# A change to a kernel

A Trainium2 kernel in raw Bass. Each change is traced through the code before it is run; then its result is given, and at the end why.

## The inputs

From the reference program:

~~~python
D_MODEL = 1024
BATCH = 1
SEQ = 256
DEPTH = 2
CHUNK = 64
HEAD_DIM = 64
A_HEADS = 8
A_WIDTH = A_HEADS * HEAD_DIM
A_LEFT_CHUNKS = 8
A_BAND = (A_LEFT_CHUNKS + 1) * CHUNK
REL_CLIP = 256
POOL_WINDOWS = (2, 4, 8, 16)
POOL_GROUPS = 4
POOL_GROUP_DIM = 128
B_WIDTH = POOL_GROUPS * POOL_GROUP_DIM
C_HEADS = 4
C_QK_WIDTH = C_HEADS * 2 * HEAD_DIM
C_V_DIM = 2 * HEAD_DIM
C_WIDTH = C_HEADS * C_V_DIM
Q_BLOCK = 128
ROPE_THETA = 500000.0
ROPE_DIM = HEAD_DIM // 4
N_BRANCH = 3
IN_SIZES = [A_WIDTH] * 3 + [B_WIDTH] + [C_QK_WIDTH] * 2 + [C_WIDTH] + [D_MODEL] * N_BRANCH
D_IN = sum(IN_SIZES)
N_EXPERTS = 64
TOP_K = 8
N_GROUPS = 8
TOPK_GROUPS = 4
EXPERT_DIM = 256
ROUTED_SCALE = 2.5
DISPATCH_BLOCK = 128
DN_ALPHA = (2 * DEPTH) ** 0.25
DN_BETA = (8 * DEPTH) ** -0.25
LN_EPS = 1e-5
RMS_EPS = 1e-5
kernel_name = "hybrid_chunk_causal_moe_trunk"
_drawn_inputs = setup_inputs
def setup_inputs(seed: int = 0) -> dict:
    key = jax.random.key(seed)
    ks = jax.random.split(key, 24)
    L, D, E, F = DEPTH, D_MODEL, N_EXPERTS, EXPERT_DIM
    def nrm(k, shape, scale):
        return jax.random.normal(k, shape, jnp.float32) * scale
    return {
        "x": nrm(ks[0], (BATCH, SEQ, D), 1.0),
        "w_in": nrm(ks[1], (L, D, D_IN), D ** -0.5),
        "rel_bias": nrm(ks[2], (L, A_HEADS, 2 * REL_CLIP + 1), 0.2),
        "pool_w": nrm(ks[3], (L, POOL_GROUPS, POOL_GROUP_DIM, POOL_GROUP_DIM), POOL_GROUP_DIM ** -0.5),
        "pool_scale": 1.0 + nrm(ks[4], (L, B_WIDTH), 0.05),
        "lambda_q1": nrm(ks[5], (L, HEAD_DIM), 0.1),
        "lambda_k1": nrm(ks[6], (L, HEAD_DIM), 0.1),
        "lambda_q2": nrm(ks[7], (L, HEAD_DIM), 0.1),
        "lambda_k2": nrm(ks[8], (L, HEAD_DIM), 0.1),
        "subln_g": 1.0 + nrm(ks[9], (L, C_V_DIM), 0.05),
        "w_branch_a": nrm(ks[10], (L, A_WIDTH, D), A_WIDTH ** -0.5),
        "w_branch_b": nrm(ks[11], (L, B_WIDTH, D), B_WIDTH ** -0.5),
        "w_branch_c": nrm(ks[12], (L, C_WIDTH, D), C_WIDTH ** -0.5),
        "w_out": nrm(ks[13], (L, D, D), D ** -0.5 * DN_BETA),
        "ln1_g": 1.0 + nrm(ks[14], (L, D), 0.05),
        "ln1_b": nrm(ks[15], (L, D), 0.02),
        "router_w": nrm(ks[16], (L, D, E), D ** -0.5),
        "router_bias": nrm(ks[17], (L, E), 0.01),
        "expert_w_gate_up": nrm(ks[18], (L, E, D, 2 * F), D ** -0.5),
        "expert_w_down": nrm(ks[19], (L, E, F, D), F ** -0.5 * DN_BETA),
        "shared_w_gate_up": nrm(ks[20], (L, D, 2 * F), D ** -0.5),
        "shared_w_down": nrm(ks[21], (L, F, D), F ** -0.5 * DN_BETA),
        "ln2_g": 1.0 + nrm(ks[22], (L, D), 0.05),
        "ln2_b": nrm(ks[23], (L, D), 0.02),
    }
def setup_inputs(seed=0):
    import zlib
    import numpy as np
    out = dict(_drawn_inputs(seed))
    spreads = {}
    factors = {}
    for name, (base, spread) in spreads.items():
        noise = np.random.default_rng([zlib.crc32(name.encode()), seed]).standard_normal(out[name].shape)
        drawn = base * np.exp(spread * noise) if base else spread * noise
        out[name] = __import__('jax').numpy.asarray(drawn.astype(out[name].dtype))
    for name, factor in factors.items():
        out[name] = (out[name] * factor).astype(out[name].dtype)
    return out
~~~

## The kernel

This version passes the check below. Parts that the changes do not touch are left out, as marked.

~~~python
from collections import namedtuple
from contextlib import ExitStack
import concourse.bass as bass
from concourse import mybir
F32 = mybir.dt.float32
F32R = mybir.dt.float32r
BF16 = mybir.dt.bfloat16
I32 = mybir.dt.int32
ALU = mybir.AluOpType
ACT = mybir.ActivationFunctionType
AX = mybir.AxisListType.X
P = 128
D = 1024
KD = D // P
S = 256
TT = S // P
L = 2
# ... lines 18 to 25 left out
USED = 56
WIDE = 3
WIDE_GROUPS = 8
ROUNDS = -(-S // USED)
GROUPS = 8
TOPK_GROUPS = 4
ROUTED_SCALE = 2.5
ALPHA = (2 * L) ** 0.25
# ... lines 34 to 37 left out
POOL_WINDOWS = (2, 4, 8, 16)
ROPE_THETA = 500000.0
ROPE_DIM = 16
ROPE_ROWS = CHUNK + ROPE_DIM
# ... lines 42 to 48 stand in the diff
            ("ga", 3584), ("ga", 4096), ("gb", 4608), ("gb", 5120), ("gc", 5632), ("gc", 6144)]
BLOCKS = ([("z", b) for b in range(9)] + [("branch", 0)] + [("z", 9), ("z", 10), ("branch", 1)]
          + [("z", 11), ("z", 12), ("branch", 2), ("out", 0), ("out", 1), ("shared_up", 0), ("shared_down", 0)])
NB = len(BLOCKS)
WBUFS = 3
# ... lines 54 to 59 left out
    after = {
        6: sc(0) + sc(1), 8: tr(0) + tr(1) + sc(2) + sc(3),
        10: [("pv", 0, 0), ("pv", 1, 0)] + tr(2) + tr(3),
        12: [("pv", 2, 0), ("pv", 3, 0)] + sc(4) + sc(5), 14: tr(4) + tr(5) + sc(6) + sc(7),
        16: [("pv", 4, 0), ("pv", 5, 0)] + tr(6) + tr(7),
        17: [("pv", 6, 0), ("pv", 7, 0)] + [("branch", 0, j) for j in range(4)], 18: [("pool", 0, 0), ("pool", 1, 0)],
# ... lines 66 to 78 left out
def rotation():
    uses = [0] * RING
    at = {}
    for l in range(L):
        for n, task in enumerate(PLAN):
            if n < FIRST_WIDE:
                b = n % 4 if l == 0 else (0, 1, 0, 1, 2, 3)[n]
            elif n < LAST_WIDE:
# ... lines 87 to 120 left out
def gathers_in(step, width, following):
    if following is None:
# ... lines 123 to 128 left out
def build(nc, x, w_in, rel_bias, pool_w, pool_scale, lambda_q1, lambda_k1, lambda_q2, lambda_k2, subln_g,
# ... lines 130 to 132 left out
    with ExitStack() as ctx:
        def sb(name, shape, dt=F32):
            return ctx.enter_context(nc.sbuf_tensor(name, shape, dt))
        def sem(name):
            return ctx.enter_context(nc.semaphore(name))
        ring_w = sb("ring_w", [P, 2, 4096])
        x_tok = sb("x_tok", [P, TT, D])
        cst = sb("cst", [P, CONST_COLS - P])
        pool_w_sb = sb("pool_w_sb", [P, KW, P])
        pool_s_sb = sb("pool_s_sb", [P, L, KW])
        subln_sb = sb("subln_sb", [P, L])
        router_sb = sb("router_sb", [P, KD, NE])
        rbias_sb = sb("rbias_sb", [P, L, NE])
# ... lines 146 to 148 left out
        eps = sb("eps", [P, 2])
        nlam = sb("nlam", [P, L])
        lam_sum = sb("lam_sum", [P, L, 2])
        neg_max = sb("neg_max", [P, 2, 4])
        sums = sb("sums", [P, 2, 4])
        recips = sb("recips", [P, 2, 4])
        stats = sb("stats", [P, 2, 6])
# ... lines 156 to 162 stand in the diff
        wsum = sb("wsum", [P, TT])
        count_f = sb("count_f", [P, 1])
        over = sb("over", [P, ROUNDS - 1])
        count_i = sb("count_i", [P, L], I32)
        slot_of = sb("slot_of", [P, TT, ROUNDS * NE + 4])
# ... lines 168 to 172 left out
        y_lo = sb("y_lo", [P, D], F32R)
# ... lines 174 to 183 left out
        dn_a = place("dn_a", 32 * KB, [P, 2, KF, D])
# ... lines 185 to 190 left out
        dn_c = place("dn_c", 0, [P, 2, KF, D])
# ... lines 192 to 195 left out
        top = place("top", 10 * KB, [P, TT * GROUPS, 8])
        beats = place("beats", 10 * KB + 512, [P, TT, GROUPS, GROUPS])
        ties = place("ties", 11 * KB, [P, TT, GROUPS, GROUPS])
# ... lines 199 to 202 left out
        def view(at, *shape, dt=F32):
# ... lines 204 to 212 left out
            elif len(shape) == 3:
# ... lines 214 to 216 left out
        dn_b = view(8192, 2, KF, D)
# ... lines 218 to 221 left out
        xe_even, ln_gb = place("xe_even", 0, [P, KD, XE]), place("ln_gb", 0, [P, 2, D])
        xe_t = [xe_even[:], view(16384, KD, XE)]
        y_hi = nc.alloc_sbuf_tensor_at("y_hi", [P, D], F32R, offset=arena_at + 4 * 19072)
# ... lines 225 to 237 left out
        unread = view(0, 1, D)[:, 0, :]
        squares, rms = view(7168, KW, S), view(8192, KW, S)
        lam_in = view(12288, L, 4, CHUNK)
# ... lines 241 to 243 left out
        y_hi_of, y_lo_of = [[nc.alloc_sbuf_tensor_at(f"y{n}_{part}", [P, KW, S], F32R, offset=arena_at + 4 * at[i])
                             for n, at in zip("abc", part_at)] for i, part in enumerate(("hi", "lo"))]
        banks = [ctx.enter_context(nc.psum_tensor(f"bank{n}", [P, 512], F32)) for n in range(8)]
        acc = [[banks[2 * t + h] for h in range(2)] for t in range(TT)]
# ... lines 248 to 251 left out
        def const(name):
            a, b = CONST[name]
            return cst[:, a:b]
        ident = const("ident")
# ... lines 256 to 288 left out
        yc_ready = sem("yc_ready")
        merged_ready = sem("merged_ready")
        merged_hi_ready = sem("merged_hi_ready")
        merged_lo_ready = sem("merged_lo_ready")
# ... lines 293 to 299 stand in the diff
        std_ready = sem("std_ready")
        ln_done = sem("ln_done")
        normed = sem("normed")
        sel_ready = sem("sel_ready")
# ... lines 304 to 322 left out
        gate_s_ready = sem("gate_s_ready")
        onehot_t_ready = sem("onehot_t_ready")
        y_done = sem("y_done")
        y_hi_ready = sem("y_hi_ready")
# ... lines 327 to 332 stand in the diff
            return (l * NT + INDEX[task], *BANK_AT[l, task])
        def bank(l, task):
            return banks[(4 + at(l, task)[1]) % 8]
        def wait_task(eng, l, task):
# ... lines 337 to 342 left out
        def more_rounds(eng, l):
            eng.wait_ge(count_ready, l + 1)
            more = eng.value_load(count_i[0:1, l:l + 1], min_val=0, max_val=ROUNDS - 1)
            return eng.snap(more).with_bounds(min_val=0, max_val=ROUNDS - 1)
# ... lines 347 to 355 left out
        def chunk_part(buffers, n):
            part = buffers[n % WBUFS][:]
            return part if CHUNKS[n][0] == "z" else part.rearrange("p (k a) n -> p k (a n)", k=KW)
# ... lines 359 to 372 left out
        def norm_std(act, l, which, t):
            act.wait_ge(var_ready, TT * (2 * l + which) + t + 1)
            nc.scalar.activation(std[:, t:t + 1], mean_var[:, t, 1:2], ACT.Sqrt,
                                 bias=eps[:, 0:1]).then_inc(std_ready, 1)
        def load_ln(eng, l, which):
            g, b = ((ln1_g, ln1_b), (ln2_g, ln2_b))[which]
# ... lines 379 to 390 left out
        def _(sp):
            sp.dma_start(cst[:, 0:P], consts[:, 0:P]).then_inc(x_in[0], 16)
            for t in range(TT):
                sp.dma_start(x_tok[:, t, :], x[0, P * t:P * t + P, :]).then_inc(x_in[t], 16)
            def load_block(l, n):
                kind, b = BLOCKS[n]
                slot, before = n % 2, n - 2
                bl = l if before >= 0 else l - 1
                before %= NB
                if bl >= 0:
                    if BLOCKS[before][0] in ("z", "branch", "out"):
                        sp.wait_ge(w_lo_ready, NC * bl + CHUNK_AT[*BLOCKS[before], 1] + 1)
                    elif BLOCKS[before][0] == "shared_up":
# ... lines 404 to 414 left out
                elif kind == "branch":
                    dst = ring_w[:, slot, :].rearrange("p (k n) -> p k n", k=KW)
                    src = (w_branch_a, w_branch_b, w_branch_c)[b][l].rearrange("(k p) n -> p k n", p=P)
                elif kind == "out":
# ... lines 419 to 445 left out
            def load_consts():
                sp.dma_start(cst[:, P:], consts[:, P:CONST["before"][0]]).then_inc(const_in, 16)
                sp.dma_start(before_in, consts[:, CONST["before"][0]:]).then_inc(const_in, 16)
# ... lines 449 to 467 left out
            for l in range(L):
# ... lines 469 to 488 left out
                sp.wait_ge(h_ready, 2 * TT * (l + 1))
# ... lines 490 to 511 left out
            for t in range(TT):
                for h in range(2):
                    cols = slice(512 * h, 512 * h + 512)
                    sp.wait_ge(normed, 2 * TT * (L - 1) + 2 * t + h + 1)
                    sp.dma_start(out[0, P * t:P * t + P, cols], x_tok[:, t, cols]).then_inc(out_done, 16)
            sp.wait_ge(out_done, 16 * 2 * TT)
        @block.gpsimd
        def _(pool):
            for l in range(L):
                pool.wait_ge(bias_in, 16 * (l + 1))
                pool.memset(bias_rev[0:CHUNK, :, 0:CHUNK], NEG).then_inc(bias_masked, 1)
                for task in PLAN:
# ... lines 524 to 528 left out
                    W = P * (qt + 1)
                    p = probs[i % 2][:, :, 0:W]
                    pool.wait_ge(recip_ready, g + 1)
                    scale = recips[:, i % 2, :].unsqueeze(2).to_broadcast([P, 4, W])
# ... lines 533 to 535 left out
                    else:
                        ins.then_inc(scaled, 1)
                        pool.wait_ge(scaled, l * 4 + i - 3)
                        pool.tensor_tensor(p[:, 0::2, :], p[:, 0::2, :], p[:, 1::2, :], ALU.add).then_inc(probs_ready, 1)
        @block.scalar
        def _(act):
# ... lines 542 to 560 left out
            for l in range(L):
                for task in PLAN:
# ... lines 563 to 573 left out
                    elif kind == "xt" and j < 3:
# ... lines 575 to 582 left out
                        if j:
                            nc.scalar.copy(xg_hi[:, j - 1],
                                           x_tok[:, j - 1, :].rearrange("p (q k) -> p k q", k=KD)).then_inc(xg_hi_ready, 1)
# ... lines 586 to 600 left out
                    elif kind == "scores" and j == 1:
                        g, W = l * UNITS + i, P * (unit(i)[1] + 1)
                        act.wait_ge(max_ready, g + 1)
                        for m in range(4):
                            p = probs[i % 2][:, m, 0:W]
                            ins = nc.scalar.activation(p, p, ACT.Exp, bias=neg_max[:, i % 2, m:m + 1],
                                                       accum_out=sums[:, i % 2, m:m + 1])
# ... lines 608 to 615 left out
                    elif kind == "rms":
                        wait_task(act, l, task)
                        free(nc.scalar.activation(rms[:, 2 * i:2 * i + 2, :], b[:].rearrange("p (c n) -> p c n", c=2),
                                                  ACT.Sqrt, bias=eps[:, 1:2], scale=1.0 / P), l, task)
                    elif kind == "router":
                        wait_task(act, l, task)
                        free(nc.scalar.activation(score[:], b[:, 0:TT * NE].rearrange("p (t e) -> p t e", t=TT),
                                                  ACT.Exp, scale=-1.0), l, task)
                        act.wait_ge(shared_up_done, 2 * l + 1)
                        nc.scalar.activation(sh_silu[:, :, P:S], acc[1][0][:, 0:2 * P].rearrange("p (c n) -> p c n", c=2),
                                             ACT.Silu).then_inc(sh_silu_ready, 1)
                    elif kind == "pv" and unit(i)[0] == 0:
# ... lines 628 to 653 left out
                if l + 1 < L:
                    load_params(act, l + 1)
                def gather_out(g, q):
                    ks = gathers(g.width)[q]
                    cols = 2 * g.width * USED
                    act.wait_ge(gathered, g.base + q + 1)
                    nc.scalar.copy(xe_t[g.half][:, ks[0]:ks[-1] + 1, 0:cols],
                                   bank_gather[q % 2][:, 0:len(ks) * cols].rearrange("p (c n) -> p c n", c=len(ks))
                                   ).then_inc(xe_ready, 1)
                def pair_step(n, odd, step=0, width=2, following=None, last=False):
                    bank_up, bank_other = (bank_even, bank_odd)[::-1 if odd else 1]
                    if last and odd and l + 1 < L:
# ... lines 666 to 668 left out
                    if last and not odd and l + 1 < L:
# ... lines 670 to 695 left out
                if l + 1 < L:
                    load_bias(act, l + 1)
                norm_std(act, l, 1, 0)
                if l + 1 < L:
                    for j in range(2):
                        x_high(l + 1, j)
# ... lines 702 to 717 stand in the diff
            steps = [0]
            def step(ins):
                ins.then_inc(dve_step, 1)
                steps[0] += 1
# ... lines 722 to 725 left out
            def setup():
# ... lines 727 to 729 left out
                v.tensor_copy(ones_b[:], const("ones")).then_inc(setup_done, 1)
                v.tensor_copy(picks[:, :, :, 4:6], const("token").unsqueeze(2).unsqueeze(3).to_broadcast([P, TT, WIDE, 2])
                              ).then_inc(setup_done, 1)
                v.memset(eps[:, 0:1], LN_EPS).then_inc(setup_done, 1)
                v.memset(slot_of[:, :, ROUNDS * NE:], -float(S)).then_inc(setup_done, 1)
                v.memset(eps[:, 1:2], RMS_EPS).then_inc(setup_done, 1)
# ... lines 736 to 752 left out
            def lambda_sums():
                dve.wait_ge(small_in, 16 * 7 * L)
                for l in range(L):
                    step(v.tensor_tensor(lam_in[:, l, 0::2, :], lam_in[:, l, 0::2, :], lam_in[:, l, 1::2, :], ALU.mult))
                    step(v.tensor_scalar(subln_sb[:, l:l + 1], subln_sb[:, l:l + 1], 1.0 - lambda_init[l], None, ALU.mult))
                settle()
                for l in range(L):
                    ins = v.tensor_reduce(lam_sum[:, l, :], lam_in[:, l, 0::2, :], AX, ALU.add)
                    if l < L - 1:
                        step(ins)
                ins.then_inc(lam_ready, 1)
            def lambdas():
# ... lines 765 to 767 left out
                for l in range(L):
                    step(v.tensor_scalar(nlam[:, l:l + 1], nlam[:, l:l + 1], -lambda_init[l], None, ALU.add))
            def x_low(l, j):
                task = ("xt", 0, j)
                dve.wait_ge(x_hi_ready, 4 * l + j + 1)
# ... lines 773 to 786 stand in the diff
                    settle()
                    v.bn_aggr(mean_var[:, t, :], stats[:].rearrange("p a b -> p (a b)")).then_inc(var_ready, 1)
            def norm_apply(l, which, t):
                    k = 2 * l + which
                    row = x_tok[:, t, :]
# ... lines 792 to 804 stand in the diff
                        if h == 0:
                            dve.wait_ge(std_ready, TT * k + t + 1)
                            step(v.reciprocal(rstd[:, t:t + 1], std[:, t:t + 1]))
                        settle()
                        v.scalar_tensor_tensor(out=row[:, cols], in0=row[:, cols], scalar=rstd[:, t:t + 1],
                                               in1=ln_gb[:, 1, cols], op0=ALU.mult, op1=ALU.add
                                               ).then_inc(normed if which else ln_done, 1)
            def rope(l, i):
                dve.wait_ge(swapped_in, 16 * 5 * (2 * l + i + 1))
                raw, swapped = (qc_t, kc_t)[i][0:ROPE_ROWS], pooled[0:ROPE_ROWS]
                sin, cos = [const(name)[0:ROPE_ROWS].unsqueeze(1).to_broadcast([ROPE_ROWS, KW, S]) for name in ("sin", "cos")]
                step(v.tensor_tensor(swapped, swapped, sin, ALU.mult))
                step(v.tensor_tensor(raw, raw, cos, ALU.mult))
                settle()
                v.tensor_tensor(raw, raw, swapped, ALU.add).then_inc(rope_ready, 1)
            def pool_windows(l):
# ... lines 821 to 824 left out
                for level in range(4):
                    n = 1 << level
                    g = slice(level, KW)
                    step(v.tensor_tensor(dst[:, g, n:], src[:, g, n:], src[:, g, :S - n], ALU.add))
# ... lines 829 to 831 left out
                for g, w in enumerate(POOL_WINDOWS):
                    s = (mixed, pooled)[g % 2]
                    ramp = const("ramp")[:, 16 * g:16 * g + 16]
                    step(v.tensor_tensor(s[:, g, 0:16], s[:, g, 0:16], ramp, ALU.mult))
                settle()
                for g, w in enumerate(POOL_WINDOWS):
                    s = (mixed, pooled)[g % 2]
                    ins = v.scalar_tensor_tensor(out=mixed[:, g, :], in0=s[:, g, :], scalar=1.0 / w, in1=ub_t[:, g, :],
                                                 op0=ALU.mult, op1=ALU.subtract)
# ... lines 841 to 843 left out
            def shared_hidden(l, t):
                dve.wait_ge(sh_silu_ready, 2 * l + t + 1)
                tokens = slice(P * t, P * t + P)
                v.tensor_tensor(sh_t[:, :, tokens], sh_silu[:, :, tokens],
                                acc[t][1][:, 0:2 * P].rearrange("p (c n) -> p c n", c=2), ALU.mult).then_inc(sh_ready, 1)
            def route(l):
                wait_evac(dve, l, ("router", 0, 0))
                step(v.tensor_scalar(score[:], score[:], 1.0, None, ALU.add))
# ... lines 852 to 854 left out
                step(v.tensor_tensor(choice[:], score[:], rbias_sb[:, l, :].unsqueeze(1).to_broadcast([P, TT, NE]),
                                     ALU.add))
                settle()
                for t in range(TT):
                    for g in range(GROUPS):
                        step(v.max(top[:, t * GROUPS + g, :], choice[:, t, 8 * g:8 * g + 8]))
                settle()
                step(v.tensor_tensor(group_s[:].rearrange("p t g -> p (t g)"), top[:, :, 0], top[:, :, 1], ALU.add))
                settle()
                one = group_s[:].unsqueeze(3).to_broadcast([P, TT, GROUPS, GROUPS])
                other = group_s[:].unsqueeze(2).to_broadcast([P, TT, GROUPS, GROUPS])
                earlier = const("earlier").unsqueeze(1).to_broadcast([P, TT, GROUPS * GROUPS])
# ... lines 867 to 870 left out
                step(v.tensor_tensor(flat, flat, earlier, ALU.mult))
                settle()
                step(v.tensor_tensor(beats[:], beats[:], ties[:], ALU.add))
                settle()
                step(v.tensor_reduce(group_r[:], beats[:], AX, ALU.add))
                settle()
                step(v.tensor_scalar(group_r[:], group_r[:], TOPK_GROUPS - 0.5, NEG, ALU.is_gt, ALU.mult))
                settle()
                by_group = choice[:].rearrange("p t (g e) -> p (t g) e", g=GROUPS)
                out_of = group_r[:].rearrange("p t g -> p (t g)").unsqueeze(2).to_broadcast([P, TT * GROUPS, 8])
                step(v.tensor_tensor(by_group, by_group, out_of, ALU.add))
# ... lines 882 to 919 left out
            def later_rounds(l):
                wait_evac(dve, l, ("rank", 0, 0))
                step(v.tensor_tensor(over[:], count_f[:, 0:1].to_broadcast([P, ROUNDS - 1]), const("rounds"), ALU.is_gt))
# ... lines 923 to 925 left out
                v.tensor_scalar(count_i[:, l:l + 1], count_f[:], 0.0, None, ALU.add).then_inc(count_ready, 1)
# ... lines 927 to 942 left out
            for l in range(L):
                for task in PLAN:
# ... lines 945 to 964 left out
                    elif kind == "scores":
                        branch, qt, g = unit(i)
                        W = P * (qt + 1)
# ... lines 968 to 970 left out
                        if branch == 0:
# ... lines 972 to 974 left out
                            add = bias_rev[:, m:m + 3:2, 0:W][:, :, ::-1]
                        else:
                            add = const("mask")[:, S - W:S].unsqueeze(1).to_broadcast([P, 2, W])
# ... lines 978 to 996 left out
                    elif kind == "pv":
# ... lines 998 to 1007 left out
                        if i == 7:
                            for k in range(4, 8):
                                wait_evac(dve, l, ("pv", k, 0))
                            v.tensor_tensor(squares, yc_t, yc_t, ALU.mult).then_inc(squares_ready, 1)
# ... lines 1012 to 1018 left out
                    elif kind == "rms":
# ... lines 1020 to 1023 left out
                        v.scalar_tensor_tensor(out=y, in0=y, scalar=subln_sb[:, l:l + 1], in1=r, op0=ALU.mult,
                                               op1=ALU.mult).then_inc(yc_ready, 1)
                    elif kind == "branch":
# ... lines 1027 to 1033 left out
                        else:
                            add = pooled[:, 2 * (j % 2):2 * (j % 2) + 2, :]
# ... lines 1036 to 1083 left out
                def picked(g, behind, col, gate_col, width):
                    dve.wait_ge(slots_turned, g.m + 1)
                    if behind is not None:
                        dve.wait_ge(onehot_t_ready, behind)
                    got = bank_picks[:, 0:6 * g.width].rearrange("p (u n) -> p u n", u=g.width)
                    for e in range(2):
                        rows = slice(SLOTS * e, SLOTS * e + SLOTS)
                        v.tensor_reduce(gate_s[rows, 0:g.width], got[rows, :, 2 * e:2 * e + 2], AX,
                                        ALU.add).then_inc(gate_s_ready, 1)
# ... lines 1093 to 1095 left out
                def pair_step(n, g, odd, step, combined_before, last=False):
# ... lines 1097 to 1099 left out
                    v.scalar_tensor_tensor(out=hid[:], in0=hid[:], scalar=gate_s[:, step:step + 1], in1=bank_up[:, FE:2 * FE],
                                           op0=ALU.mult, op1=ALU.mult).then_inc(hid_ready, 1)
                    dve.wait_ge(hid_turned, n + 1)
                    v.tensor_copy(hid_t[:], bank_up[:, 0:FE].rearrange("p (k n) -> p k n", k=KF)).then_inc(hid_t_ready, 1)
                    if combined_before is not None:
                        dve.wait_ge(combined, combined_before)
                    v.tensor_scalar(onehot_t[:], const("tokens"), token_s[:, step:step + 1], None, ALU.is_equal).then_inc(onehot_t_ready, 1)
                    if last and l + 1 < L:
                        split_low(l + 1, 2)
                    for h in range(2):
# ... lines 1110 to 1112 left out
                        part = slice(512 * h, 512 * h + 512)
                        v.tensor_tensor(y_lo[:, part], (bank_other, bank_up)[h][:], y_hi[:, part].bitcast(F32),
# ... lines 1115 to 1139 left out
                for u in range(2):
                    n = 2 * start - 2 + u
                    pair_step(n, double(start - HALVES, l, 3, 1), u, u, n - l, last=u == 1)
                    if u == 0 and l + 1 < L:
# ... lines 1144 to 1155 stand in the diff
                if l + 1 < L:
                    for j in range(2):
                        x_low(l + 1, j)
                norm_apply(l, 1, 1)
        @block.tensor
        def _(pe):
            mm = nc.tensor.matmul
# ... lines 1163 to 1170 left out
            def route_tile(l, t):
                for k in range(KD):
                    if k % KW == 0:
                        wait_evac(pe, l, ("xt", 1, 2 * t + k // KW))
                    ins = mm(bank(l, ("router", 0, 0))[:, NE * t:NE * t + NE], x_t[:, k, P * t:P * t + P],
                             router_sb[:, k, :], start=(k == 0), stop=(k == KD - 1))
                return ins
            def shared_up(half, t):
                weights = slot_of_block(BLOCK_OF["shared_up", 0], KD)
                tokens = slice(P * t, P * t + P)
                for c in range(2):
                    col = FE * half + P * c
                    for k in range(KD):
                        ins = mm(acc[t][half][:, P * c:P * c + P], weights[:, k, col:col + P],
                                 x_t[:, k, tokens], start=(k == 0), stop=(k == KD - 1))
                return ins
            def first_tile(l, u, t):
                n = CHUNK_AT["z", 0, u]
                tokens = slice(P * t, P * t + P)
# ... lines 1190 to 1192 left out
                for a, w in ((0, 0), (0, 1), (1, 0)) if l else ((0, 0), (1, 0), (0, 1)):
                    for k in range(KD):
# ... lines 1195 to 1205 left out
                        ins = mm(b[:, S * t:S * t + S], (x_hi, x_lo)[a][:, k, tokens], chunk_part((w_hi, w_lo)[w], n)[:, k, :],
                                 start=(k == 0 and a + w == 0), stop=(k == KD - 1 and (w if l == 0 else a) == 1))
                return ins
            def keep_warm(b, n, lhs, rhs):
                for _ in range(n):
                    mm(b[:, 0:rhs.shape[1]], lhs, rhs, start=True, stop=True)
            def ahead(l, u, half, passes):
                n = CHUNK_AT["z", 0, u]
                b = bank(l, ("z", u, 0))
                for a, w in passes:
                    for k in range(KW * half, KW * half + KW):
                        mm(b[:, 0:S], (x_hi, x_lo)[a][:, k, 0:P], chunk_part((w_hi, w_lo)[w], n)[:, k, :],
                           start=(k == 0 and a + w == 0), stop=(k == KD - 1 and a == 1))
            start = shorts = 0
            for l in range(L):
                for task in PLAN:
                    kind, i, j = task
                    if task == ("xt", 1, 0):
                        for wide in WIDE_LAST:
                            wait_evac(pe, l, wide)
                        for h in range(2):
                            for part, t in ((0, 0), (0, 1), (1, 0), (1, 1)) if h == 0 else ((0, 0), (1, 0), (0, 1), (1, 1)):
                                n = CHUNK_AT["out", h, part]
# ... lines 1229 to 1231 left out
                                for kk in range(KW):
                                    k = KW * part + kk
                                    if t == h == kk % 2 == 0:
                                        pe.wait_ge(merged_lo_ready, 4 * l + k // 2 + 1)
                                    for a, w in ((0, 0), (0, 1), (1, 0)):
                                        ins = mm(acc[t][h][:], (merged_hi, merged_lo)[a][:, k, P * t:P * t + P],
                                                 w_parts[w][:, kk, :], start=(k == 0 and a + w == 0),
                                                 stop=(k == KD - 1 and a == 1))
                                if part == 1:
                                    ins.then_inc(h_ready, 1)
                                elif h == 0 and t == 1:
# ... lines 1243 to 1245 left out
                    if kind == "xt":
                        t = j // 2
                        if (l, i, j) == (0, 0, 0):
# ... lines 1249 to 1255 stand in the diff
                            pe.wait_ge(*((ln_done, TT * l + t + 1) if i else (normed, 4 * (l - 1) + j + 1)))
                        for c in range(4):
                            k = 4 * (j % 2) + c
                            block = x_tok[:, t, k::KD] if i else x_tok[:, t, P * k:P * k + P]
                            ins = nc.tensor.transpose(b[:, P * c:P * c + P], block, ident)
                    elif kind == "z" and i < 2:
                        if (l, i) == (0, 0):
                            keep_warm(b, 4, hid[:, 0:P], hid[:])
                        for t in range(TT) if l == 0 else (1,):
                            ins = first_tile(l, i, t)
                    elif kind == "z":
# ... lines 1267 to 1270 left out
                        for c in range(2):
                            cols = slice(P * c, P * c + P)
                            for k in range(KD):
                                for a, w in ((0, 0), (0, 1), (1, 0)):
                                    wk, xk = (hi, lo)[a][:, k, :], (x_hi, x_lo)[w][:, k, :]
                                    if by_token:
                                        lhs, rhs = (x_hi, x_lo)[a][:, k, cols], (hi, lo)[w][:, k, :]
                                    else:
                                        lhs, rhs = wk[:, cols], xk
                                    ins = mm(b[:, S * c:S * c + S], lhs, rhs, start=(k == 0 and a + w == 0),
                                             stop=(k == KD - 1 and a == 1))
                    elif kind == "scores":
                        branch, qt, g = unit(i)
                        W = P * (qt + 1)
# ... lines 1285 to 1290 left out
                        for m in range(2):
                            ins = mm(b[:, W * m:W * m + W], q_t[branch][rows, 2 * g + m, P * qt:P * qt + P],
                                     k_t[branch][rows, 2 * g + m, 0:W], start=True, stop=True)
                    elif kind == "turn":
# ... lines 1295 to 1297 left out
                        for n, m in enumerate(maps):
                            for kt in range(qt + 1):
                                c = P * (n * (qt + 1) + kt)
                                ins = nc.tensor.transpose(b[:, c:c + P], probs[i % 2][:, m, P * kt:P * kt + P], ident)
                    elif kind == "pv":
# ... lines 1303 to 1309 left out
                        for m in range(4 if branch == 0 else 2):
                            for kt in range(qt + 1):
# ... lines 1312 to 1317 left out
                                ins = mm(o, val, probs_t[i % 2][:, m, kt, :], start=(kt == 0), stop=(kt == qt))
                    elif kind == "pool":
                        pe.wait_ge(mixed_ready, l + 1)
                        pe.wait_ge(params_in, 32 * (l + 1))
                        for c in range(2):
                            g = 2 * i + c
                            ins = mm(b[:, S * c:S * c + S], pool_w_sb[:, g, :], mixed[:, g, :], start=True, stop=True)
                    elif kind == "rms":
# ... lines 1326 to 1328 left out
                        for c in range(2):
                            ins = mm(b[:, S * c:S * c + S], const("ones"), squares[:, 2 * i + c, :], start=True, stop=True)
                    elif kind == "branch":
# ... lines 1332 to 1340 left out
                        for c in range(2):
                            cols = slice(P * (2 * (j % 2) + c), P * (2 * (j % 2) + c) + P)
# ... lines 1343 to 1384 left out
                def gather(g, q):
# ... lines 1386 to 1389 left out
                    cols = 2 * g.width * USED
# ... lines 1391 to 1405 left out
                def down_shared(t, h):
                    n = BLOCK_OF["shared_down", 0]
                    pe.wait_ge(sh_ready, 2 * l + t + 1)
                    for k in range(KF):
                        ins = mm(acc[t][h][:], sh_t[:, k, P * t:P * t + P],
                                 ring_w[:, n % 2, D * k + 512 * h:D * k + 512 * h + 512],
                                 start=(k == 0), stop=(k == KF - 1))
                    return ins
                def combine(half):
                    for t in range(TT):
                        for part in (y_hi, y_lo):
                            ins = mm(acc[t][half][:], onehot_t[:, P * t:P * t + P], part[:, 512 * half:512 * half + 512],
                                     start=False, stop=True, skip_group_check=True)
                    return ins
                def pair_step(n, g, odd, step, slot, loads, following=None, first=False):
# ... lines 1421 to 1425 left out
                    for k in range(KD):
# ... lines 1427 to 1430 left out
                        for e in range(2):
                            c = USED * (2 * step + e)
                            ins = mm(bank_up[SLOTS * e:SLOTS * e + USED, :], xe_t[g.half][:, k, c:c + USED],
# ... lines 1434 to 1444 left out
                    for k in range(KF):
                        ins = nc.tensor.transpose(bank_up[:, P * k:P * k + P], hid[:, k::KF], ident)
# ... lines 1447 to 1454 left out
                    for h in range(2):
                        for k in range(KF):
                            for e in range(2):
                                ins = mm((bank_other, bank_up)[h][SLOTS * e:SLOTS * e + SLOTS, :],
# ... lines 1459 to 1494 left out
                pe.wait_ge(onehot_t_ready, 2 * start)
                pe.wait_ge(y_ready, 4 * start - 1)
                for t in range(TT):
# ... lines 1498 to 1511 stand in the diff
    def put(name, value):
        a, b = CONST[name]
        c[:, a:b] = value
    p = np.arange(P)
    half = ROPE_DIM // 2
    inv = np.float32(ROPE_THETA) ** (-np.arange(0, ROPE_DIM, 2, dtype=np.float32) / np.float32(ROPE_DIM))
    ang = np.arange(S, dtype=np.float32)[:, None] * inv[None, :].astype(np.float32)
    cos, sin = np.ones((P, S), np.float32), np.zeros((P, S), np.float32)
    for base in (0, CHUNK):
        for n in range(half):
            for at in (base + n, base + half + n):
                cos[at], sin[at] = np.cos(ang[:, n]), np.sin(ang[:, n])
            sin[base + n] = -np.sin(ang[:, n])
    put("cos", cos)
    put("sin", sin)
    put("ident", np.eye(P, dtype=np.float32))
    mask = np.zeros((P, S), np.float32)
    mask[:CHUNK, S - CHUNK:] = NEG
    put("mask", mask)
    put("iota", np.where(np.arange(SLOTS) < USED, np.arange(SLOTS), 2.0 * S)[None, :])
    put("rounds", USED * np.arange(1.0, ROUNDS)[None, :])
    g = np.arange(GROUPS)
# ... lines 1534 to 1539 stand in the diff
    put("ramp", np.concatenate([w / np.minimum(t + 1, w) for w in POOL_WINDOWS]).astype(np.float32)[None, :])
    return c
_INS = ["x", "w_in", "rel_bias", "pool_w", "pool_scale", "lambda_q1", "lambda_k1", "lambda_q2", "lambda_k2",
        "subln_g", "w_branch_a", "w_branch_b", "w_branch_c", "w_out", "ln1_g", "ln1_b", "router_w", "router_bias",
        "expert_w_gate_up", "expert_w_down", "shared_w_gate_up", "shared_w_down", "ln2_g", "ln2_b"]
def kernel(**inputs):
# ... lines 1546 to 1551 left out
    for name in _INS:
        a = _np.ascontiguousarray(inputs[name])
        arrays[f"in_{name}"] = a
        args.append(nc.dram_tensor(f"in_{name}", a.shape, _mybir.dt.from_np(a.dtype), kind="ExternalInput").ap())
    table = _constants()
    arrays["in_consts"] = table
    args.append(nc.dram_tensor("in_consts", table.shape, _mybir.dt.from_np(table.dtype), kind="ExternalInput").ap())
    args.append([0.8 - 0.6 * float(_np.exp(-0.3 * l)) for l in range(L)])
    args.append(nc.dram_tensor("out_0", (1, S, D), _mybir.dt.float32, kind="ExternalOutput").ap())
# ... lines 1561 to 1563 left out
~~~

## The check

Each version is built for the chip and then run in the instruction-level simulator with its race detector on. The run must end, and the outputs must be finite and agree with the reference within bounds. A version can fail by a data race, a semaphore race, a deadlock, NaN or inf, wrong values, a read of memory that it has not written, or a refusal by the build. The simulator fills memory that was never written with NaN and refuses most reads of bytes that still belong to an earlier tile.

## Change 1, to the kernel above

~~~diff
--- before.py
+++ after.py
@@ -42,7 +42,7 @@
 CONST = {}
 CONST_COLS = 0
 for _name, _width in (("ident", P), ("cos", S), ("sin", S), ("mask", S), ("iota", SLOTS),
-                      ("earlier", GROUPS * GROUPS), ("ones", P), ("ramp", 4 * 16), ("rounds", ROUNDS - 1), ("token", TT), ("tokens", S), ("before", P)):
+                      ("earlier", GROUPS * GROUPS), ("ones", P), ("alpha", P), ("ramp", 4 * 16), ("rounds", ROUNDS - 1), ("token", TT), ("tokens", S), ("before", P)):
     CONST[_name] = (CONST_COLS, CONST_COLS + _width)
     CONST_COLS += _width
 Z_BLOCKS = [("va", 1024), ("qa", 0), ("ka", 512), ("qc", 2048), ("kc", 2560), ("vc", 3072), ("ub", 1536),
@@ -156,7 +156,7 @@
         mean_var = sb("mean_var", [P, TT, 2])
         std = sb("std", [P, TT])
         rstd = sb("rstd", [P, TT])
-        moments = sb("moments", [P, 4])
+        moments = sb("moments", [P, 8])
         sel_b = sb("sel_b", [P, TT, NE], BF16)
         group_s = sb("group_s", [P, TT, GROUPS])
         group_r = sb("group_r", [P, TT, GROUPS])
@@ -293,7 +293,6 @@
         out_chunk_done = sem("out_chunk_done")
         h_ready = sem("h_ready")
         var_ready = sem("var_ready")
-        summed = sem("summed")
         sum_ready = sem("sum_ready")
         mean_ready = sem("mean_ready")
         squares_summed = sem("squares_summed")
@@ -327,6 +326,7 @@
         y_ready = sem("y_ready")
         combined = sem("combined")
         acc_done = sem("acc_done")
+        sum_done = sem("sum_done")
         dve_step = sem("dve_step")
         loads_cleared = sem("loads_cleared")
         def at(l, task):
@@ -702,16 +702,24 @@
                 if l + 1 < L:
                     norm_std(act, l, 1, 1)
                 else:
-                    row = x_tok[:, 1, :]
-                    act.wait_ge(summed, 2)
-                    nc.scalar.activation(unread, row, ACT.Identity, accum_out=moments[:, 0:1]).then_inc(sum_ready, 1)
-                    act.wait_ge(sum_ready, 1)
-                    nc.scalar.activation(moments[:, 1:2], moments[:, 0:1], ACT.Identity, scale=-1.0 / D).then_inc(mean_ready, 1)
+                    for h in range(2):
+                        act.wait_ge(sum_done, 2 * l + h + 1)
+                        nc.scalar.activation(unread[:, 512 * h:512 * h + 512], acc[1][h][:], ACT.Identity,
+                                             accum_out=moments[:, 2 + h:3 + h]).then_inc(sum_ready, 1)
+                    act.wait_ge(sum_ready, 2)
+                    nc.scalar.activation(moments[:, 0:1], moments[:, 2:3], ACT.Identity, scale=-1.0 / D).then_inc(mean_ready, 1)
                     act.wait_ge(mean_ready, 1)
-                    nc.scalar.activation(unread, row, ACT.Square, bias=moments[:, 1:2],
-                                         accum_out=moments[:, 2:3]).then_inc(squares_summed, 1)
-                    act.wait_ge(squares_summed, 1)
-                    nc.scalar.activation(std[:, 1:2], moments[:, 2:3], ACT.Sqrt, bias=eps[:, 0:1],
+                    nc.scalar.activation(moments[:, 1:2], moments[:, 3:4], ACT.Identity, scale=-1.0 / D,
+                                         bias=moments[:, 0:1]).then_inc(mean_ready, 1)
+                    act.wait_ge(mean_ready, 2)
+                    for h in range(2):
+                        nc.scalar.activation(unread[:, 512 * h:512 * h + 512], acc[1][h][:], ACT.Square, bias=moments[:, 1:2],
+                                             accum_out=moments[:, 4 + h:5 + h]).then_inc(squares_summed, 1)
+                    act.wait_ge(squares_summed, 2)
+                    nc.scalar.activation(moments[:, 6:7], moments[:, 4:5], ACT.Identity, scale=1.0 / D,
+                                         bias=eps[:, 0:1]).then_inc(squares_summed, 1)
+                    act.wait_ge(squares_summed, 3)
+                    nc.scalar.activation(std[:, 1:2], moments[:, 5:6], ACT.Sqrt, bias=moments[:, 6:7],
                                          scale=1.0 / D).then_inc(std_ready, 1)
         @block.vector
         def _(dve):
@@ -773,14 +781,20 @@
                 free(v.tensor_tensor(x_tile(x_lo, j), bank(l, task)[:].rearrange("p (c n) -> p c n", c=4),
                                      x_tile(x_hi, j).bitcast(F32), ALU.subtract), l, task)
             def residual(l, which, t, h):
-                dve.wait_ge(acc_done if which else h_ready, 2 * TT * l + TT * h + t + 1)
+                if which:
+                    dve.wait_ge(acc_done, 2 * l + h + 1)
+                else:
+                    dve.wait_ge(h_ready, 2 * TT * l + TT * h + t + 1)
                 part = x_tok[:, t, 512 * h:512 * h + 512]
                 step(v.scalar_tensor_tensor(out=part, in0=part, scalar=ALPHA, in1=acc[t][h][:],
                                             op0=ALU.mult, op1=ALU.add))
             def norm_stats(l, which, t):
                     for h in range(2):
                         part = x_tok[:, t, 512 * h:512 * h + 512]
-                        if not (which == 1 and t == h == 0):
+                        if which == t == 1:
+                            part = acc[1][h][:]
+                            dve.wait_ge(sum_done, 2 * l + h + 1)
+                        elif not (which == 1 and t == h == 0):
                             residual(l, which, t, h)
                         settle()
                         step(v.bn_stats(stats[:, h, :], part))
@@ -792,13 +806,12 @@
                     dve.wait_ge(ln_in, 32 * (k + 1))
                     by_act = (l, which, t) == (L - 1, 1, 1)
                     if by_act:
-                        dve.wait_ge(mean_ready, 1)
-                        dve.wait_ge(squares_summed, 1)
+                        dve.wait_ge(mean_ready, 2)
                     else:
                         dve.wait_ge(var_ready, TT * k + t + 1)
                     for h in range(1 + which):
                         cols = slice(512 * h, 512 * h + 512) if which else slice(0, D)
-                        step(v.scalar_tensor_tensor(out=row[:, cols], in0=row[:, cols],
+                        step(v.scalar_tensor_tensor(out=row[:, cols], in0=acc[1][h][:] if which == t == 1 else row[:, cols],
                                                     scalar=moments[:, 1:2] if by_act else mean_var[:, t, 0:1],
                                                     in1=ln_gb[:, 0, cols], op0=ALU.add if by_act else ALU.subtract,
                                                     op1=ALU.mult))
@@ -1144,12 +1157,6 @@
                         for c in range(2):
                             split_low(l + 1, c)
                 norm_stats(l, 1, 0)
-                if l == L - 1:
-                    for h in range(2):
-                        dve.wait_ge(acc_done, 2 * TT * l + TT * h + 2)
-                        part = x_tok[:, 1, 512 * h:512 * h + 512]
-                        v.scalar_tensor_tensor(out=part, in0=part, scalar=ALPHA, in1=acc[1][h][:],
-                                               op0=ALU.mult, op1=ALU.add).then_inc(summed, 1)
                 norm_apply(l, 1, 0)
                 if l + 1 < L:
                     norm_stats(l, 1, 1)
@@ -1249,7 +1256,7 @@
                             pe.wait_ge(hid_clear, 1)
                             keep_warm(b, 4, hid[:, 0:P], hid[:])
                         elif (i, j) == (0, 0):
-                            keep_warm(b, 4, ident, cst[:, P:P + 512])
+                            keep_warm(b, 2, ident, cst[:, P:P + 512])
                         if i == 0 and l == 0:
                             pe.wait_ge(x_in[t], 32 if t == 0 else 16)
                         else:
@@ -1498,14 +1505,18 @@
                     for part in (y_hi, y_lo):
                         ins = mm(acc[t][0][:], onehot_t[:, P * t:P * t + P], part[:, 0:512],
                                  start=False, stop=True, skip_group_check=True)
-                    ins.then_inc(acc_done, 1)
+                    if t == 0:
+                        ins.then_inc(acc_done, 1)
                 for part, ready in ((y_hi, y_hi_ready), (y_lo, y_ready)):
                     pe.wait_ge(ready, 4 * start)
                     for t in range(TT):
                         ins = mm(acc[t][1][:], onehot_t[:, P * t:P * t + P], part[:, 512:1024],
                                  start=False, stop=True, skip_group_check=True)
-                        if part is y_lo:
+                        if part is y_lo and t == 0:
                             ins.then_inc(acc_done, 1)
+                for h in range(2):
+                    mm(acc[1][h][:], const("alpha"), x_tok[:, 1, 512 * h:512 * h + 512],
+                       start=False, stop=True, skip_group_check=True).then_inc(sum_done, 1)
 def _constants():
     import numpy as np
     c = np.zeros((P, CONST_COLS), np.float32)
@@ -1534,6 +1545,7 @@
     put("earlier", (g[None, :] < g[:, None]).astype(np.float32).reshape(1, -1))
     put("before", (p[:, None] < p[None, :]).astype(np.float32))
     put("ones", 1.0)
+    put("alpha", ALPHA * np.eye(P, dtype=np.float32))
     put("token", 1.0 + p[:, None] + P * np.arange(TT)[None, :])
     put("tokens", 1.0 + np.arange(S)[None, :])
     t = np.arange(16)
~~~

### Trace

1. The diff, in order.
- `CONST` gains `("alpha", P)` after "ones", so `cst` grows by 128 columns (512 bytes per partition).
- `moments` goes from 4 to 8 columns (16 bytes).
- `summed` is deleted and `sum_done` is added.
- ACT's last-layer statistics for token tile 1 now read `acc[1][h]` in halves.
- `residual` waits on `acc_done` with count `2 * l + h + 1`.
- `norm_stats` takes `part = acc[1][h][:]` for `which == t == 1`.
- `norm_apply` waits `mean_ready` 2, drops the `squares_summed` wait, and reads `acc[1][h]`.
- DVE's last-layer residual block for tile 1 goes.
- `keep_warm` at `(i, j) == (0, 0)` runs 2 matmuls in place of 4.
- PE increments `acc_done` for t == 0 only, then adds `const("alpha")` times `x_tok[:, 1, ...]` into `acc[1][h]` and increments `sum_done`.
- `_constants` fills "alpha" with `ALPHA * np.eye(P)`.

2. Is "alpha" in memory before PE reads it? It stands before "before" in `CONST`, so the load `cst[:, P:], consts[:, P:CONST["before"][0]]` carries it. `cst` has `CONST_COLS - P` columns, and the last P belong to "before", which goes to `before_in`; the sizes still agree. "ones" and "ident" come from the same table, and "ones" shares the alpha transfer. The first alpha matmul follows a whole layer whose rms matmuls use `const("ones")`; PE's own wait on `const_in` is left out, but that chain needs the transfer. `keep_warm` reads `cst[:, P:P + 512]`, which is cos and sin, untouched. Growth is 528 bytes, and the total cannot be formed.

3. Arithmetic of the new matmul. alpha is diagonal, so its transpose is itself, and `lhsT.T @ rhs` gives ALPHA times the row. The output is [128, 512] fp32, one bank: bank 2 for h=0 and bank 3 for h=1. `start=False` adds onto the sums that `down_shared` opened with `start=(k == 0)` and `combine` extended. The Trainium skill's PSUM page says that a matmul without the first flag adds where the bit is set, and those columns were all written. Both operands are F32 in SBUF.

4. Does PE read the right `x_tok`? It must hold the LN1 output. PE's transposes for `xt` with i=1, t=1 wait `ln_done` at `TT * l + t + 1`, earlier in PE's order. Nothing printed alters tile 1 between that and `norm_apply(l, 1, 1)`, since the residual call for tile 1 is skipped. ALPHA is now applied once, by PE.

5. Counts of `acc_done`. Per layer there are two increments: t=0 in half 0, and `y_lo` with t=0 in half 1. For l=0 the waits are 1 and 2; for l=1, 3 and 4. All are reachable, with PE completing in order. `residual(l, 1, 0, 0)` is called from a left-out line and uses the same function. Another waiter on `acc_done` in left-out lines cannot be seen.

6. Counts of `sum_done`: l=0 gives 1, 2; l=1 gives 3, 4. DVE waits 1, 2 in `norm_stats(0, 1, 1)`; ACT waits 3, 4 in the last layer. PE does not need either reader to issue the two matmuls, so no cycle arises. While ACT or DVE reads bank 2 after the first, PE writes bank 3, a different bank. DVE's residual of tile 0 reads banks 0 and 1.

7. ACT's chain. Two Identity passes accumulate s0 and s1 into columns 2 and 3, `sum_ready` reaches 2, then the wait for 2. Column 0 = -s0/D, wait `mean_ready` 1, column 1 = -s1/D + column 0, wait 2: minus the mean. The Squares accumulate into columns 4 and 5, wait 2; column 6 = q0/D + eps, wait 3; std = sqrt(q1/D + column 6). Every read follows a wait for its writer. `unread` halves are disjoint in one pass, and the second pass follows `sum_ready` 2.

8. May `unread` overwrite live bytes? The old guard was `summed` 2. The new one, `sum_done` 3, comes after every combine on PE, which closes PE's readers of the arena. DVE's last `y_lo` writes lie behind `y_ready`, which PE waited for. This closes on what is printed.

9. Layer 0, tile 1: `bn_stats` reads banks 2 and 3 directly, a legal VectorE read. `scalar_tensor_tensor` has one PSUM tensor and one SBUF tensor, within the one-PSUM-input limit. Its write to `x_tok` comes after `sum_done` 2, so PE's alpha read is over. When does PE reuse banks 2 and 3? Layer 1's first tasks take rotation values 0 to 3, which map to banks 4 to 7. `xt` j=2 and j=3 wait `normed` 3 and 4, signalled after the `acc[1]` reads. Wide tasks come later in PE's order, hence behind them.

10. Layer 1, `norm_apply(1, 1, 1)`. DVE's write of `x_tok[:, 1]` was formerly held by `squares_summed` because ACT read that row. ACT no longer reads it, and `mean_ready` 2 implies `sum_done` 4, so PE's read is done too. The column read, `moments[:, 1:2]`, is not rewritten.

11. Removing that wait leaves one pair: after `mean_ready` 2, ACT squares bank 2 and then bank 3, while DVE's first STT may read bank 2. The h=1 STT follows `std_ready`, hence follows the Squares. Is the h=0 pair a fault? No bytes are written, so values are safe and an ordinary race needs a writer. The Trainium skill's PSUM page, however, counts ScalarE-read against VectorE-read of one bank and quadrant as a collision on the chip. Nothing orders these two. In time, after std for tile 0, DVE has a reciprocal and three 512-wide STTs (about 0.69 us each, over 2 us), and ACT has two 512-wide passes and two small ones, about 2 us, then the Square. Overlap is plausible. Whether the simulator's detector counts two reads is not shown.

12. Weighing. Values, counts, memory ownership and write-read order all close. The riskiest new access is DVE's read of `acc[1][0]` beside ACT's Square: unordered, but read against read with no writer. The writes around it are closed by `sum_done` and `mean_ready`. The forecast is a pass, with a bank conflict as the main alternative.

Verdict before the run: it passes the check (chance of passing: 66 in 100).

### Result

The version failed with a data race.

~~~text
PsumBankConflict: PSUM bank conflict (core 0): DVE READ(bank2) and the earlier Activation READ(bank2) both use PSUM bank 2, partitions 0-31, and nothing orders them: the earlier instruction is Activation instruction #633 and engine DVE is only synchronized with Activation instructions through #632.
Prior Instruction I-2458 : ACT Activation wait:S[mean_ready]>=2 out=[dt.float32@arena_set:[[20480, 128], [1, 512]], dt.float32@moments_set+4:[[8, 128], [1, 1]]] in=[dt.float32@bank2_set:[[512, 128], [1, 512]], dt.float32@moments_set+1:[[8, 128], [1, 1]], 1, 0] func=ActivationFunctionType.Square  update:S[squares_summed]++1
Current Instruction I-4948 : DVE TensorScalarPtr wait:S[mean_ready]>=2 out=[dt.float32@x_tok_set+1024:[[2048, 128], [1, 512]]] in=[dt.float32@bank2_set:[[512, 128], [1, 512]], dt.float32@moments_set+1:[[8, 128], [1, 1]], dt.float32@ln_gb_73_set:[[2048, 128], [1, 512]]] op0=AluOpType.add reverse0=False op1=AluOpType.mult reverse1=False apply_transpose=False is_tensor_scalar_addr=False is_scalar_tensor_tensor=True is_tensor_tensor_scan=False negate_second_output=False  update:S[dve_step]++1
~~~

## Trying a fix

Step 11 found this pair. Activation instruction #633 (I-2458) is the Square on bank2; DVE's I-4948 is `norm_apply`'s h=0 read of it. `mean_ready` 2 reaches only #632. The dropped `squares_summed` wait must return at count 1, covering bank2; `std_ready` covers bank3.

~~~diff
--- before.py
+++ after.py
@@ -808,4 +808,5 @@
                     if by_act:
                         dve.wait_ge(mean_ready, 2)
+                        dve.wait_ge(squares_summed, 1)
                     else:
                         dve.wait_ge(var_ready, TT * k + t + 1)
~~~

The first Square on `acc[1][0]` raises `squares_summed` to 1, so DVE's h=0 read follows it; the h=1 read already follows `std_ready`. ACT needs nothing from that DVE read, so no cycle arises. Counts 2 and 3 come later from the same engine, in order. No space is added. Layer 0 has only DVE reading these banks after `sum_done`. What remains is a second fault hidden behind this one or values out of bounds. Chance of passing: 88 in 100.

The patched version passed the check.

The run confirms that the ordered pair passes; it does not show what a chip does, since the patched version was not run on one. The patch cures the fault: DVE's bank 2 read now follows ACT's bank 2 `Square`. It gives up only the overlap of those two reads, and ACT's bank 3 `Square` may still run beside DVE. The printed code shows no second place to mend. That only DVE reads these banks in layer 0 after `sum_done` rests in part on lines that are left out; the printed lines agree with it. The `keep_warm` and `alpha` hunks were not tested alone.

## Why change 1 failed

The deciding rule is from the Trainium skill's PSUM page, and the check enforces it: two engines may not use one bank and quadrant at once, reads against reads included. On a chip, an overlap raises `PSUM_COLLISION` and colliding readers mostly get wrong data. Before the change both engines read the row of `x_tok` in SBUF, where no bank rule applies, and the `squares_summed` wait kept DVE's in-place write behind ACT's read.

The trace in hindsight. Step 11 found the exact pair, wrote "Nothing orders these two", and then left it as "Whether the simulator's detector counts two reads is not shown". Its claim "No bytes are written, so values are safe" is false: the PSUM page it cited says that colliding readers mostly get wrong data. Step 12 repeated this as "read against read with no writer", and its statement that values close is false for the same reason. The check as printed does not say whether a data race covers a PSUM bank conflict, but the page states the rule for reads too.

Step 10 is true of `x_tok`, but it tested the removed `squares_summed` wait only against that row and the `moments` column, though the same hunk moved the read to a bank that ACT was still reading. The patched version restores that wait at count 1, for the bank and not for the row.

To carry over. When a change moves an operand from SBUF to PSUM, list every access to that bank and demand that waits, directly or through a chain, order any two from different engines that share a bank and quadrant, reads against reads included; a wait that was dropped because its old write hazard is gone may be the one that is now needed.
